# A change to a kernel

A Trainium2 kernel in raw Bass. Each change is traced through the code before it is run; then its result is given, and at the end why.

## The inputs

From the reference program:

~~~python
D_MODEL = 1024
BATCH = 1
SEQ = 256
DEPTH = 1
ATT_HEAD_DIM = 128
ATT_HEADS = 8
ATT_WIDTH = ATT_HEADS * ATT_HEAD_DIM
MOBA_BLOCK = 256
MOBA_TOPK = 3
MOBA_QCHUNK = 64
REL_BUCKETS = 32
REL_MAX_DIST = 2048
MLSTM_HEADS = 4
MLSTM_WIDTH = D_MODEL
MLSTM_HEAD_DIM = MLSTM_WIDTH // MLSTM_HEADS
MLSTM_CHUNK = 64
QKV_BLOCK = 4
CONV_WIDTH = 4
MIX_WIDTH = ATT_WIDTH + MLSTM_WIDTH
IN_COLS = 4 * ATT_WIDTH + 2 * MLSTM_WIDTH
RMS_EPS = 1e-6
LN_EPS = 1e-5
_first_inputs = first_inputs
_narrow_inputs = first_inputs
CHUNK = 64
Q_BLOCK = 128
HEAD_DIM = 64
N_DIFF_HEADS = 4
N_SB_HEADS = 8
DIFF_WIDTH = N_DIFF_HEADS * 2 * HEAD_DIM
SB_WIDTH = N_SB_HEADS * HEAD_DIM
MIX_WIDTH_2 = DIFF_WIDTH + SB_WIDTH
IN_WIDTH = 3 * MIX_WIDTH_2
D_FF = 4 * D_MODEL
ROPE_THETA = 10000.0
NORM_EPS = 1e-6
N_MOD = 6
DEPTH_3 = 2
MEM_LEN = 256
MEM_HEADS = 4
MEM_WIDTH = MEM_HEADS * HEAD_DIM
MIX_WIDTH_3 = D_MODEL
CONV_CH = MIX_WIDTH_3 - MEM_WIDTH
CONV_WIDTH_3 = 31
SWA_Q_HEADS = 12
WINDOW = 128
def setup_inputs(seed=0):
    out = dict(first_inputs(seed))
    for name, value in second_inputs(seed + 1).items():
        if name != "x":
            out[name + "_2"] = value
    for name, value in third_inputs(seed + 2).items():
        if name != "x":
            out[name + "_3"] = value
    return out
def setup_inputs(seed=0):
    import zlib
    import numpy as np
    out = dict(_drawn_inputs(seed))
    spreads = {}
    factors = {'mix_norm_g_2': 6.391,
     'lambda_q1_2': 3.499,
     'lambda_k1_2': 3.386,
     'lambda_k2_2': 3.326,
     'diff_subln_g_2': 3.196,
     'ffn_norm_g_2': 3.861,
     'mem_norm_g_3': 2.861,
     'mem_k_norm_g_3': 4.863,
     'cv_memq_norm_g_3': 5.591,
     'sw_k_norm_g_3': 2.979,
     'sw_memq_norm_g_3': 6.935}
    for name, (base, spread) in spreads.items():
        noise = np.random.default_rng([zlib.crc32(name.encode()), seed]).standard_normal(out[name].shape)
        drawn = base * np.exp(spread * noise) if base else spread * noise
        out[name] = jnp.asarray(drawn.astype(out[name].dtype))
    for name, factor in factors.items():
        out[name] = (out[name] * factor).astype(out[name].dtype)
    return out
~~~

## The kernel

This version passes the check below. Parts that the changes do not touch are left out, as marked.

~~~python
from contextlib import ExitStack
import numpy as np
import concourse.bass as bass
from concourse import mybir
F32 = mybir.dt.float32
F32R = mybir.dt.float32r
I32 = mybir.dt.int32
ALU = mybir.AluOpType
ACT = mybir.ActivationFunctionType
AX = mybir.AxisListType.X
P = 128
S = 256
NT = S // P
D = 1024
KC = D // P
# ... lines 16 to 32 left out
NEXP, FFE = 8, 3584
CAP, TILES = 96, 3
EXTRA = (2 * S) // (CAP + 1)
NROUND = NEXP + EXTRA
# ... lines 37 to 64 left out
def constants():
# ... lines 66 to 100 left out
    parts = {
# ... lines 102 to 107 left out
        "iota": np.broadcast_to(np.arange(P)[None, :], (P, P)), "lower": np.broadcast_to((j < e).reshape(1, 64), (P, 64)),
        "eid": np.broadcast_to(np.arange(8)[None, :], (P, 8)), "slots": np.broadcast_to(np.arange(8)[None, :], (P, 8)),
        "tok": p + P * np.arange(NT)[None, :] - S, "spare": p + S,
        "quads": np.concatenate([4 * (S + 32 * np.arange(TILES)[None, :] + p % 32) + p // 32, p // 32], 1),
        "eps": np.broadcast_to(np.array([[RMS_EPS, LN_EPS]]), (P, 2)),
    }
    at, out, n = {}, [], 0
    parts = {k: parts[k] for k in EARLY + tuple(k for k in parts if k not in EARLY)}
    for k, a in parts.items():
        at[k] = (n, n + a.shape[1])
# ... lines 118 to 122 left out
        self.name, self.sem, self.val, self.base = name, sem, val, base
class Count:
    def __init__(self, known=None):
        self.known, self.seen, self.n, self.sems = known, {}, {}, {}
        self.loop, self.start, self.per = None, {}, {}
    def sem(self, name):
        if name not in self.sems:
            self.sems[name] = self.make(name)
        return self.sems[name]
    def enter(self, r):
        self.loop, self.start = r, dict(self.n)
    def leave(self, again=False):
# ... lines 135 to 139 left out
        self.loop = None
    def value(self, name, v):
        per = self.known.per.get(name, 0) if self.known else 0
        return v if self.loop is None or per == 0 else self.loop * per + v
    def sig(self, name, *key, by=1):
        self.n[name] = self.n.get(name, 0) + by
        self.seen[(name,) + key] = self.n[name]
        return Signal(name, self.sem(name), self.value(name, self.n[name]), self.n[name])
    def at(self, name, *key):
        v = self.known.seen[(name,) + key] if self.known else 1
        return self.sem(name), self.value(name, v)
# ... lines 151 to 207 left out
def program(nc, A, out, const_at, known=None, upto=9):
# ... lines 209 to 212 left out
    with ctx:
# ... lines 214 to 221 left out
        def C(name, n=0):
            a, b = const_at[name]
            v = consts[:, a:b]
            return v.rearrange("p (a b) -> p a b", a=n) if n else v
        ident, ones = C("ident"), C("ones")
# ... lines 227 to 229 left out
        xres = sb("xres", NT, D)
# ... lines 231 to 299 left out
        with ExitStack() as phase:
# ... lines 301 to 303 left out
            gated = (sm("gated_0", TILES, 512), sm("gated_1", TILES, 384))
            actT = (sm("actT_0", TILES, 16, 32), sm("actT_1", TILES, 12, 32))
            ey, hg = sm("ey", TILES, 256), sm("hg", KC, CAP)
            Pm, rows_q = sm("Pm", NT, CAP), sm("rows_q", TILES, 256)
            gate_of, target = sm("gate_of", TILES), sm("target", TILES)
            targeti, nexti = sm("targeti", TILES, dt=I32), sm("nexti", TILES, dt=I32)
            row_table, spares = sm("row_table", TILES, 2), sm("spares", NROUND + 1, 2)
            entry, placei = sm("entry", NT, 2, 2), sm("placei", NT, 2, dt=I32)
            room = sm("room", 512)
        ps = [ctx.enter_context(nc.psum_tensor(f"bank{i}", [P, 512], F32)) for i in range(4)]
# ... lines 314 to 317 left out
        xrows = nc.dram_tensor("xrows", (S + P, D), F32, kind="Internal").ap()
# ... lines 319 to 419 left out
        def everywhere(src, n):
            return bass.AP(tensor=src.tensor, offset=src.offset, ap=[[0, P], [1, n]])
        block = ctx.enter_context(nc.Block())
        @block.sync
        def _(sp):
            for t in range(NT):
                sp.dma_start(xres[:, t, :], A["x"].rearrange("a (t p) d -> p (a t) d", p=P)[:, t, :]).then_inc(c.sem(f"x_in{t}"), 16)
            for dst, src in vload[0][1]:
                sp.dma_start(dst, src).then_inc(c.sem("vrows_in0"), 16)
            def piece(key, *loads):
# ... lines 430 to 433 left out
                if n >= RING:
                    name, v = W.known.freed[n - RING] if W.known else ("piece_used", 1)
                    sp.wait_ge(c.sem(name), v)
                for dst, src in loads:
                    sp.dma_start(dst(ring[:, s, :]), src).then_inc(c.sem(f"landed{s}"), 16)
# ... lines 439 to 457 left out
            for i, g in enumerate(B1_ORDER):
# ... lines 459 to 461 left out
                if i == 1:
                    sp.dma_start(consts[:, 2 * P:n_early], A["consts"][:, 2 * P:n_early]).then_inc(c.sem("consts_in"), 16)
                    for x in range(1, 4):
                        for dst, src in vload[x][1]:
                            sp.dma_start(dst, src).then_inc(c.sem(f"vrows_in{x}"), 16)
                    sp.dma_start(wif[:, :, :], A["w_if"][0].rearrange("(k p) n -> p k n", p=P)).then_inc(c.sem("wif_in"), 16)
                    sp.dma_start(brow[0:1, :], A["b_if"]).then_inc(c.sem("wif_in"), 16)
                if i == 5:
                    sp.dma_start(consts[:, n_early:], A["consts"][:, n_early:]).then_inc(c.sem("late_in"), 16)
                columns("ada", A["ada_w_2"][0], 512 * ADA[i])
                if i == 0:
                    for m, name in enumerate(("wq_m", "wk_m", "wv_m")):
                        sp.dma_start(wraw[:, 8 * m:8 * m + 8, :], A[name][0].rearrange("(k n) i o -> (n i) k o", k=8))\
# ... lines 475 to 487 left out
                for k in (3, 0, 1, 2):
                    chunk_rows("cv_out", A["cv_w_out_3"][0], k)
                ffn("dn", gate=A["cv_w_gate_3"][0], up=A["cv_w_up_3"][0], down=A["cv_w_down_3"][0])
            if upto >= 4:
                v = A["sw_w_in_3"][0].rearrange("(k p) n -> p k n", p=P)
                for g in range(2):
                    for h in range(2):
                        piece(("sw_in", g, h),
                              *((shaped(4, 512, P * x + H64 * y, P * x + H64 * (y + 1)),
                                 v[:, 4 * h:4 * h + 4, 384 * g + 192 * y + H64 * x:384 * g + 192 * y + H64 * (x + 1)])
                                for x in range(3) for y in range(2)),
                              (shaped(4, 512, 384), v[:, 4 * h:4 * h + 4, 768 + P * g:768 + P * (g + 1)]))
                columns("sw_in", A["sw_w_in_3"][0], 1024)
                for k in range(4):
                    chunk_rows("sw_out", A["sw_w_out_3"][0], k)
            if upto >= 5:
                W.first = W.n
                gate, up = (A[f"sw_we_{x}_3"].rearrange("a e (p k) n -> (a e) p k n", p=P) for x in ("gate", "up"))
                down = A["sw_we_down_3"].rearrange("a e f n -> (a e) f n")
                def expert(e):
                    for j, (name, k) in enumerate(ROUND_PIECES):
                        i, half = j % XSLOTS, int(name[-1])
                        for q in range(4):
                            sp.wait_ge(*(c.at(f"x_used{q}", j - XSLOTS) if j >= XSLOTS else c.before(f"x_used{q}", j + len(ROUND_PIECES) - XSLOTS)))
                        if j < RING:
                            name_, v = W.known.freed[W.first + j - RING] if W.known else ("piece_used", 1)
                            sp.wait_ge(c.sem(name_), v)
                        elif j < XSLOTS:
                            sp.wait_ge(*J.full("aO", SW_PAIRS + SM_PAIRS - 1))
                            if j == XSLOTS - 1:
                                sp.wait_ge(*c.at("piece_used", "so", 3))
                        if name[:4] == "down":
                            f0 = half * XWIDE[0]
                            src = down[e, f0:f0 + XWIDE[half], :].rearrange("(p r) n -> p (r n)", p=P)[:, k * XWIDE[half]:(k + 1) * XWIDE[half]]
                        else:
                            src = (gate if name[:4] == "gate" else up)[e, :, k, half * XWIDE[0]:half * XWIDE[0] + XWIDE[half]]
                        sp.dma_start(xslot(i)[:, 0:XWIDE[half]], src).then_inc(c.sem(xlanded(i)[0]), 16)
                with sp.Fori(0, NEXP) as r:
                    c.loop = r
                    expert(r)
                    c.loop = None
                sp.wait_ge(*c.at("rounds_ready"))
                n_rounds = sp.value_load(ridi[0:1, 15:16], min_val=NEXP, max_val=NROUND)
                with sp.If(n_rounds > NEXP):
                    with sp.Fori(NEXP, n_rounds) as r:
                        e = sp.value_load(ridi[0:1, bass.ds(r, 1)], min_val=0, max_val=NEXP - 1)
# ... lines 534 to 545 stand in the diff
            sp.wait_ge(c.sem("out_stored"), 32 * NT)
        @block.tensor
        def _(pe):
            mm = nc.tensor.matmul
            def landed(key):
                s, v = W.known.landing[key] if W.known else (0, 16)
                pe.wait_ge(c.sem(f"landed{s}"), v if c.loop is None else c.loop * 96 + v)
                return ring[:, s, :]
            def chunks(name, col, cols=512):
                if cols == 256:
                    v = landed((name, col, 0)).rearrange("p (k n) -> p k n", k=KC)
                    return [v[:, k, :] for k in range(KC)], [(name, col, 0)]
                w = []
                for h in range(2):
                    v = landed((name, col, h)).rearrange("p (k n) -> p k n", k=4)
                    w += [v[:, k, :] for k in range(4)]
                return w, [(name, col, 0), (name, col, 1)]
            def done(last, *key):
                s = J.filled(*key)
                last.then_inc(s.sem, 1)
                return s
            def free(keys, signal):
                for k in keys:
                    W.free(k, signal)
            def turn(stage, src, n=KC, qs=None):
                for q in qs or range(n // 2):
                    b = J.fill(pe, stage, q)
                    for j in range(2):
                        for t in range(NT):
                            last = nc.tensor.transpose(ps[b][:, j * S + t * P:j * S + (t + 1) * P],
                                                       src[:, t, (2 * q + j) * P:(2 * q + j + 1) * P], ident)
                    done(last, stage, q)
            def keep_busy(n):
                for _ in range(n):
                    mm(acc[0][:, 0:S], ident, C("upto", 2)[:, 0, :], start=True, stop=True)
            def turn_x(stage, idle=(0, 0)):
                banks = [J.fill(pe, stage, q) for q in range(KC // 2)]
                for t in range(NT):
                    for _ in range(idle[t]):
                        mm(ps[banks[-1]][:, P:S], ident, ones, start=True, stop=True)
                    for k in range(KC):
                        if k % 4 == 0:
                            pe.wait_ge(*c.at("normed", stage, 2 * t + k // 4))
                        last = nc.tensor.transpose(ps[banks[k // 2]][:, k % 2 * S + t * P:k % 2 * S + (t + 1) * P],
                                                   nrm[:, t, k * P:(k + 1) * P], ident)
                        if t == NT - 1 and k % 2:
                            done(last, stage, k // 2)
            def turned(stage, n=4):
                for q in range(n):
                    pe.wait_ge(*J.emptied(stage, q))
# ... lines 596 to 695 left out
            def head_rms(stage, *qs):
                for q in qs:
                    pe.wait_ge(*c.at("squares", stage, q))
                    b = J.fill(pe, stage, q)
                    done(mm(ps[b][:, :], C("half"), hsq[:, q % 2, :], start=True, stop=True), stage, q)
# ... lines 701 to 706 left out
            for t in range(NT):
                pe.wait_ge(c.sem(f"x_in{t}"), 16)
                for k in range(KC):
                    last = nc.tensor.transpose(ps[banks[k // 2]][:, k % 2 * S + t * P:k % 2 * S + (t + 1) * P],
                                               xres[:, t, k * P:(k + 1) * P], ident)
# ... lines 712 to 771 left out
            done(mm(ps[b][0:HEADS1, 0:511], relb[0:33, :], C("rel")[0:33, :], start=True, stop=True), "rel")
# ... lines 773 to 801 left out
            done(mm(ps[b][0:8, 0:S], brow[0:1, 0:8], C("upto", 2)[0:1, 0, :], start=False, stop=True), "gates")
# ... lines 803 to 811 left out
            for k in range(NT):
                mm(ps[b][0:MH, 0:S], gl[:, k, 4:8], C("upto", 2)[:, k, :], start=(k == 0), stop=(k == 1))
# ... lines 814 to 817 left out
            for t in range(NT):
                for k in range(t + 1):
                    last = mm(ps[b][:, t * 4:t * 4 + 4], C("upto", 2)[:, k, t * P:(t + 1) * P], gl[:, k, 4:8],
# ... lines 821 to 826 left out
            for i in range(MH + 1):
                if i < MH:
                    b = J.fill(pe, "mA", i)
                    for t, col, nk in T384:
                        last = mm(ps[b][:, col:col + nk * P], C("hsel", MH)[0:MH, i, :], aT[0:MH, 0:nk * P], start=True, stop=True)
# ... lines 832 to 903 left out
            def stick_sums(i):
                pe.wait_ge(*c.at("log1m_ready", i))
                for h in (2 * i, 2 * i + 1):
                    l1 = sz[i % 3][:, h % 2, :]
                    b = J.fill(pe, "sbs", h)
                    mm(ps[b][:, 0:S], C("after"), l1[:, 0:S], start=True, stop=False)
                    mm(ps[b][:, P:S], ones, l1[:, S:S + P], start=False, stop=True)
                    done(mm(ps[b][:, S:S + P], C("after"), l1[:, S:S + P], start=True, stop=True), "sbs", h)
# ... lines 912 to 918 left out
            def rotate(q):
                pe.wait_ge(*c.at("wide_free", 3 + q // 2, q % 2))
                b = J.fill(pe, "rot", q)
                done(mm(ps[b][:, :], C("rot"), (kraw if q >= 2 else qraw)[:, q % 2, :], start=True, stop=True), "rot", q)
# ... lines 923 to 1247 left out
            def rms_rows(g):
                b = J.fill(pe, "swr", g)
                for x in range(4):
                    if x % 2 == 0:
                        pe.wait_ge(*c.at("sw_squares", 2 * g + x // 2))
                    last = mm(ps[b][0:8, 0:S], C("pick")[:, 6 - 2 * x:14 - 2 * x], swsq[2 * g + x // 2][:, x % 2 * S:x % 2 * S + S],
                              start=(x == 0), stop=(x == 3))
                if g:
                    pe.wait_ge(*c.at("sw_squares", 4))
                    for x in range(2):
                        last = mm(ps[b][H64:H64 + 8, 0:S], C("pick")[:, 6 - 2 * x:14 - 2 * x], swsq[0][:, x * S:x * S + S], start=(x == 0), stop=(x == 1))
                done(last, "swr", g)
            def rms_spread(g):
                pe.wait_ge(*c.at("rms_rows", g))
                for y in range(2 + g):
                    b, rows = J.fill(pe, "swb", g, y), slice(0, 8) if y < 2 else slice(H64, H64 + 8)
                    for j in range(2):
                        last = mm(ps[b][:, j * S:(j + 1) * S], C("rows8", 4)[rows, 2 * (y % 2) + j, :], rms8[rows, g, :], start=True, stop=True)
# ... lines 1266 to 1370 left out
            for t in range(NT):
                for k in range(t + 1):
                    mm(ps[b][:, t * 8:t * 8 + 8], C("before", 2)[:, k, t * P:(t + 1) * P], rt[:, 1, k, :], start=(k == 0), stop=(k == t))
# ... lines 1374 to 1389 left out
            def expert_round(r, again):
                c.enter(r)
                def came(j):
                    name, base = xlanded(j % XSLOTS)
                    pe.wait_ge(c.sem(name), c.loop * 96 + base + 32 * (j // XSLOTS + 1))
                    return xslot(j % XSLOTS)
                def wide_sums(name, half):
                    n = XWIDE[half] // 4
                    for k in range(KC):
                        j = ROUND_PIECES.index((f"{name}{half}", k))
                        w = came(j)
                        for x in range(TILES):
                            for q in range(4):
                                last = mm(wide_banks[half][x][32 * q:32 * q + 32, 0:n], hg[:, k, 32 * x:32 * x + 32], w[:, n * q:n * (q + 1)],
                                          start=(k == 0), stop=(k == KC - 1))
                                if x == TILES - 1:
                                    last.then_inc(c.sig(f"x_used{q}", j).sem, 1)
                def down_sums(half):
                    n = XWIDE[half] // 512
                    pe.wait_ge(*c.at("gated_turned", half))
                    for p in range(4):
                        j = ROUND_PIECES.index((f"down{half}", 2 * p))
                        w = [came(j), came(j + 1)]
                        for i in range(n):
                            for x in range(TILES):
                                for q in range(4):
                                    piece, at_ = divmod((4 * i + q) * 256, XWIDE[half])
                                    o = (acc[2][32 * q:32 * q + 32, 256 * x:256 * x + 256] if x < 2 else acc[3][32 * q:32 * q + 32, 0:256])
                                    last = mm(o, actT[half][:, x, n * p + i, :], w[piece][:, at_:at_ + 256],
                                              start=(half + p + i == 0 and x != 1), stop=(half == 1 and p == 3 and i == n - 1 and x != 0))
                                    if x == TILES - 1 and i in (1, n - 1):
                                        last.then_inc(c.sig(f"x_used{q}", j + (i > 1)).sem, 1)
                pe.wait_ge(*c.before("rows_turned", "next"))
                wide_sums("gate", 0)
                wide_sums("gate", 1)
                for x in range(TILES):
                    pe.wait_ge(*c.at("gate_taken", 0, x))
                wide_sums("up", 0)
                for x in range(TILES):
                    pe.wait_ge(*c.at("gate_taken", 1, x))
                wide_sums("up", 1)
                pe.wait_ge(*c.at("ey_ready"))
                down_sums(0)
                down_sums(1)
                c.leave(again)
            for r in range(NEXP - 1):
                expert_round(r, True)
            pe.wait_ge(*c.at("rounds_ready"))
            n_rounds = pe.value_load(ridi[0:1, 15:16], min_val=NEXP, max_val=NROUND)
# ... lines 1439 to 1444 stand in the diff
                s = s or c.sig("act_step")
                ins.then_inc(s.sem, 1)
                act.wait_ge(s.sem, s.val)
            def go(ins, s):
                ins.then_inc(s.sem, 1)
            f = nc.scalar.activation
            act.dma_start(consts[:, 0:2 * P], A["consts"][:, 0:2 * P]).then_inc(c.sem("ident_in"), 16)
            act.dma_start(relb[0:32, :], A["rel_bias"]).then_inc(c.sem("rel_in"), 16)
            act.wait_ge(*c.at("exponent"))
            do(f(st[:, 62:63], st[:, 63:64], ACT.Sqrt))
            act.wait_ge(c.sem("x_in1"), 16)
            do(f(nrm[:, 1, :], xres[:, 1, :], ACT.Square, accum_out=st[:, 1:2]))
            act.wait_ge(*c.at("squares_v", "pre"))
            for t in range(NT):
                do(f(st[:, 2 + t:3 + t], st[:, t:t + 1], ACT.Sqrt, scale=1.0 / D, bias=st[:, 63:64]), c.sig("root", "pre", t))
            def copy(dst, key, cols=512, lo=0, rows=slice(0, P), func=ACT.Copy):
                act.wait_ge(*J.full(*key))
                do(f(dst, ps[J.bank(*key)][rows, lo:lo + cols], func), J.free(*key))
            def pair(buf, q):
                return buf[:, 2 * q:2 * q + 2, :].rearrange("p a b -> p (a b)")
            def exps(stage, i, segs, buf, sink=None):
                act.wait_ge(*c.at("max_ready", stage, i))
                for t, col, nk in segs:
                    x = tile(stage)[:, buf, col:col + nk * P]
                    do(f(x, x, ACT.Exp, bias=smx[:, buf, t:t + 1], accum_out=smx[:, buf, 2 + t:3 + t]),
                       c.sig("exp_done", stage, i) if t == 1 and sink is None else None)
                if sink is not None:
                    for t in range(NT):
                        do(f(smx[:, buf, 6 + t:7 + t], sink, ACT.Exp, bias=smx[:, buf, t:t + 1]),
                           c.sig("exp_done", stage, i) if t == 1 else None)
            def probs_T(stage, h, segs, prev):
                if h >= 2:
                    act.wait_ge(*J.full(prev, h - 2))
                copy(probT[:, h % 2, 0:P * sum(nk for _, _, nk in segs)], (stage + "T", h), P * sum(nk for _, _, nk in segs))
            def head_rms(stage, raws, q0=0):
                for q, raw in enumerate(raws, q0):
                    if q >= 2:
                        act.wait_ge(*J.full(stage, q - 2))
                    do(f(hsq[:, q % 2, :], raw, ACT.Square), c.sig("squares", stage, q))
                    act.wait_ge(*J.full(stage, q))
                    if q >= 2:
                        act.wait_ge(*c.at("head_normed", stage, q - 2))
                    do(f(rsw[:, q % 2, :], ps[J.bank(stage, q)][:, :], ACT.Sqrt, scale=1.0 / H64, bias=C("eps")[:, 0:1]),
                       J.free(stage, q))
            def columns_of(g):
                copy(vcol[:, g, 0:vload[g][0]], ("vec", g), vload[g][0])
# ... lines 1491 to 1499 left out
            act.dma_start(relrow.rearrange("p h n -> h p n"),
                          bass.AP(tensor=rel_rows.tensor, offset=rel_rows.offset, ap=[rel_rows.ap[0], [0, P], rel_rows.ap[1]]))\
# ... lines 1502 to 1549 left out
            for first, lo, n in ((255, 0, P), (127, P, S)):
                act.dma_start(relbias[:, :, lo:lo + n],
                              bass.AP(tensor=relrow.tensor, offset=first, ap=[[HEADS1 * 511 - 1, P], [511, HEADS1], [1, n]]))\
# ... lines 1553 to 1582 left out
            def roots(stage, *ts):
                s0 = 4 * NORMS.index(stage)
                for t in ts:
                    ss, r = st[:, s0 + t:s0 + t + 1], st[:, s0 + 2 + t:s0 + 3 + t]
                    for h in range(2):
                        act.wait_ge(*c.at("x_part", stage, 2 * t + h))
                        do(f(junk[:, 512:1024], xres[:, t, h * 512:(h + 1) * 512], ACT.Square, accum_out=ss))
                        if h == 0:
                            do(f(r, ss, ACT.Identity, scale=1.0 / D, bias=C("eps")[:, 0:1]))
# ... lines 1592 to 1631 left out
            for x in range(2 * NT):
# ... lines 1633 to 1637 left out
                else:
                    do(f(r, ss, ACT.Identity, scale=1.0 / D, bias=C("eps")[:, 0:1]))
# ... lines 1640 to 1834 left out
            do(f(smx[:, 0, 0:4], ps[J.bank("cvar")][:, 0:4], ACT.Sqrt, scale=1.0 / CONV, bias=C("eps")[:, 1:2]), J.free("cvar"))
# ... lines 1836 to 1862 left out
            def sw_root(g):
                act.wait_ge(*J.full("swr", g))
                for rows in (slice(0, 8), slice(H64, H64 + 8))[0:1 + g]:
                    do(f(rms8[rows, g, :], ps[J.bank("swr", g)][rows, 0:S], ACT.Sqrt, scale=1.0 / H64, bias=C("eps")[rows, 0:1]),
# ... lines 1867 to 1944 left out
            n_rounds = act.value_load(ridi[0:1, 15:16], min_val=NEXP, max_val=NROUND)
            wide_banks = (ps[0], ps[1], ps[2]), (ps[3], acc[0], acc[1])
            down_banks = (acc[2][:, 0:256], acc[2][:, 256:512], acc[3][:, 0:256])
            do(f(gated[0][:, 0, 0:1], ones[:, 0:1], ACT.Silu))
            with act.Fori(0, n_rounds) as r:
# ... lines 1950 to 1953 left out
                act.wait_ge(*c.before("rows_added", TILES - 1))
                act.wait_ge(*c.before("targets_set"))
                for x in range(TILES):
                    do(f(ey[:, x, :], down_banks[x], ACT.Copy, scale=gate_of[:, x:x + 1]), c.sig("ey_ready") if x == TILES - 1 else None)
                for half in range(2):
# ... lines 1959 to 1961 left out
                    for x in range(TILES):
                        do(f(gated[half][:, x, :], wide_banks[half][x][:, 0:n], ACT.Silu), c.sig("gate_taken", half, x))
                c.leave()
            c.loop = n_rounds - 1
            for q in range(4):
                act.wait_ge(*c.at(f"x_used{q}", last_piece))
            act.wait_ge(*c.at("rows_added", TILES - 1))
            act.wait_ge(*c.at("targets_set"))
            for x in range(TILES):
                do(f(ey[:, x, :], down_banks[x], ACT.Copy, scale=gate_of[:, x:x + 1]), c.sig("ey_last", x))
            c.loop = None
        @block.vector
        def _(dve):
            v = nc.vector
            def do(ins, s=None):
                s = s or c.sig("vec_step")
                ins.then_inc(s.sem, 1)
                dve.wait_ge(s.sem, s.val)
            def rep(ap, n):
                return bass.AP(tensor=ap.tensor, offset=ap.offset, ap=[ap.ap[0], [0, n], ap.ap[1]])
            def spread(ap, n):
                return bass.AP(tensor=ap.tensor, offset=ap.offset, ap=[ap.ap[0], ap.ap[1], [0, n]])
# ... lines 1984 to 2007 left out
            def logits(stage, i, segs, buf, scale, bias, slope=None, sink=None):
# ... lines 2009 to 2012 left out
                    do(v.tensor_scalar(x, b[:, 0:n], scale, None, ALU.mult), J.free(stage + "S", i))
                else:
                    do(v.scalar_tensor_tensor(x, b[:, 0:n], scale, bias, ALU.mult, ALU.add), J.free(stage + "S", i))
                if slope is not None:
                    do(v.scalar_tensor_tensor(x, C("dist"), slope, x, ALU.mult, ALU.add))
# ... lines 2018 to 2036 left out
            def add_sums(stage, into, last, gate=None):
                def add(t, h):
                    dve.wait_ge(*(c.at(*last) if t + h == 2 else c.at("sums", stage, 2 * t + h)))
                    x, a = xres[:, t, h * 512:(h + 1) * 512], acc[2 * t + h][:, :]
# ... lines 2041 to 2050 left out
            def scale_x(stage, t, h):
                r = st[:, 4 * NORMS.index(stage) + 2 + t:4 * NORMS.index(stage) + 3 + t]
                cs = slice(h * 512, (h + 1) * 512)
                do(v.tensor_scalar(nrm[:, t, cs], xres[:, t, cs], r, None, ALU.mult), c.sig("normed", stage, 2 * t + h))
# ... lines 2055 to 2120 left out
            do(v.tensor_tensor_reduce(junk[:, :], xres[:, 0, :], xres[:, 0, :], 1.0, 0.0, ALU.mult, ALU.add, st[:, 0:1]), c.sig("squares_v", "pre"))
# ... lines 2122 to 2176 left out
            for m in range(24):
                w = wraw[:, m, :]
                do(v.tensor_tensor(bd[:, m, :].rearrange("p (n o) -> p n o", o=4), rep(w, 32),
                                   C("block4").rearrange("p (n o) -> p n o", o=4), ALU.mult), c.sig("bd_ready") if m == 23 else None)
# ... lines 2181 to 2213 left out
            for i in range(MH + 1):
                if i < MH:
                    x = logit[:, i % 4, 0:384]
                    do(v.tensor_tensor(x, bank("mA", i)[:, 0:384], C("causal"), ALU.add), J.free("mA", i))
# ... lines 2218 to 2314 left out
            def post1(t, h):
# ... lines 2316 to 2320 left out
                do(v.tensor_tensor(xres[:, t, cs], xres[:, t, cs], nrm[:, t, cs], ALU.add), c.sig("x_part", "mix2", 2 * t + h))
# ... lines 2322 to 2330 left out
            earlier = rep(C("earlier"), 2)
            def rope(q):
# ... lines 2333 to 2335 left out
                do(v.tensor_tensor(a, x, rep(C("cos"), 2), ALU.mult))
                do(v.tensor_tensor(d, bank("rot", q)[:, :].rearrange("p (a b) -> p a b", a=2), rep(C("sin"), 2), ALU.mult), J.free("rot", q))
# ... lines 2338 to 2353 left out
            def diff_logits(h):
                for j in (2 * h, 2 * h + 1):
                    logits("d", j, T384, j % 6, H64 ** -0.5, C("chunk"))
# ... lines 2357 to 2463 left out
            def final2(t, h):
                x, r = xres[:, t, h * 512:(h + 1) * 512], st[:, 4 * NORMS.index("final2") + 2 + t:4 * NORMS.index("final2") + 3 + t]
# ... lines 2466 to 2704 left out
            do(v.tensor_copy(rid[:, 0:8], C("eid")))
# ... lines 2706 to 2709 left out
            def axes(ap, *dims):
                return bass.AP(tensor=ap.tensor, offset=ap.offset, ap=[ap.ap[0], *dims])
# ... lines 2712 to 2715 left out
            lower = axes(C("lower"), [0, NT], [8, 8], [1, 8])
            do(v.tensor_copy(flat(l), bank("logits")[:, 0:16]), J.free("logits"))
            do(v.tensor_tensor(above, others, mine, ALU.is_gt))
            do(v.tensor_tensor(below, others, mine, ALU.is_equal))
# ... lines 2720 to 2726 left out
            do(v.tensor_copy(targeti[:, :], C("quads")[:, 0:TILES]), c.sig("targets_set", "first"))
            def dispatch(at_, *name):
                for t in range(NT):
                    do(v.tensor_scalar(Pm[:, t, :], C("iota")[:, 0:CAP], pos[:, 0, t, at_], pos[:, 1, t, at_], ALU.is_equal, ALU.mult),
# ... lines 2731 to 2745 left out
            for l in range(2):
                more = level[:, 8 * l:8 * l + 8]
                do(v.tensor_scalar(more, count, float((l + 1) * CAP), None, ALU.is_gt))
                do(v.tensor_tensor(before_, rep(more, 8), C("lower").rearrange("p (e j) -> p e j", e=8), ALU.mult))
# ... lines 2750 to 2753 left out
                do(v.tensor_tensor(one[:, l, :, :], rep(rank, EXTRA), spread(C("slots")[:, 0:EXTRA], 8), ALU.is_equal))
                do(v.tensor_tensor(one[:, l, :, :], one[:, l, :, :], rep(more, EXTRA), ALU.mult))
            do(v.tensor_scalar(rid[:, 15:16], rid[:, 15:16], float(NEXP), None, ALU.add))
            do(v.tensor_tensor(either, one[:, 0, :, :], one[:, 1, :, :], ALU.add))
            do(v.tensor_tensor(named, either, rep(C("eid"), EXTRA), ALU.mult))
# ... lines 2759 to 2765 left out
            do(v.tensor_scalar(offset, offset, float(CAP), None, ALU.mult))
# ... lines 2767 to 2769 left out
            far = float(2 * NROUND * CAP)
            do(v.tensor_scalar(here, slot, 0.0, None, ALU.is_ge))
            do(v.tensor_tensor(here, here, chosen, ALU.mult))
            do(v.tensor_scalar(first, slot, float(CAP), None, ALU.is_lt))
            do(v.tensor_tensor(here, here, first, ALU.mult))
            do(v.tensor_scalar(at_r, rep(C("iota")[:, 0:NROUND], NT), float(CAP), None, ALU.mult))
            do(v.tensor_tensor(at_r, at_r, slot, ALU.add))
            do(v.tensor_tensor(place, at_r, here, ALU.mult))
            do(v.tensor_reduce(xtr[:, 4, 0:NT], place, AX, ALU.max))
            do(v.tensor_scalar(place, at_r, -far, None, ALU.add))
            do(v.tensor_tensor(place, place, here, ALU.mult))
            do(v.tensor_reduce(xtr[:, 5, 0:NT], place, AX, ALU.min))
            do(v.tensor_scalar(xtr[:, 5, 0:NT], xtr[:, 5, 0:NT], far, None, ALU.add))
            do(v.tensor_copy(placei[:, :, 0], xtr[:, 5, 0:NT]))
            do(v.tensor_copy(placei[:, :, 1], xtr[:, 4, 0:NT]))
            do(v.tensor_tensor(first, at_r, spread(xtr[:, 5, 0:NT], NROUND), ALU.is_equal))
            do(v.tensor_tensor(here, here, gate_r, ALU.mult))
            do(v.tensor_tensor(first, first, here, ALU.mult))
            do(v.tensor_reduce(entry[:, :, 0, 0], first, AX, ALU.add))
            do(v.tensor_reduce(entry[:, :, 1, 0], here, AX, ALU.add))
            do(v.tensor_tensor(entry[:, :, 1, 0], entry[:, :, 1, 0], entry[:, :, 0, 0], ALU.subtract))
            for x in range(2):
                do(v.tensor_scalar(entry[:, :, x, 1], C("tok"), float(S), None, ALU.add), c.sig("entries_ready") if x else None)
            def name_rows(key):
                dve.wait_ge(*c.at("rows_loaded", key))
                do(v.tensor_scalar(target[:, :], row_table[:, :, 1], 4.0, C("quads")[:, TILES:TILES + 1], ALU.mult, ALU.add))
                do(v.tensor_copy(nexti[:, :], target[:, :]), c.sig("rows_named", key))
            name_rows("first")
            wide_banks = (ps[0], ps[1], ps[2]), (ps[3], acc[0], acc[1])
            n_rounds = dve.value_load(ridi[0:1, 15:16], min_val=NEXP, max_val=NROUND)
            with dve.Fori(0, n_rounds) as r:
                c.enter(r)
                dve.wait_ge(*c.at("rows_added", TILES - 1))
                do(v.tensor_copy(gate_of[:, :], row_table[:, :, 0]))
                do(v.tensor_copy(targeti[:, :], nexti[:, :]), c.sig("targets_set"))
                name_rows("next")
                for half in range(2):
                    n = XWIDE[half] // 4
                    for q in range(4):
                        dve.wait_ge(*c.at(f"x_used{q}", ROUND_PIECES.index((f"up{half}", KC - 1))))
                    for x in range(TILES):
                        dve.wait_ge(*c.at("gate_taken", half, x))
                        do(v.tensor_tensor(gated[half][:, x, :], gated[half][:, x, :], wide_banks[half][x][:, 0:n], ALU.mult))
                        do(v.transpose(actT[half][:, x, :, :], gated[half][:, x, :].rearrange("p (i c) -> p c i", i=32)),
                           c.sig("gated_turned", half) if x == TILES - 1 else None)
                dve.wait_ge(*c.at("rows_in", TILES - 1))
                for x in range(TILES):
                    do(v.transpose(hg[:, :, 32 * x:32 * x + 32], rows_q[:, x, :].rearrange("p (i k) -> p k i", i=32)),
# ... lines 2818 to 2823 stand in the diff
            def do(ins, s=None):
                s = s or c.sig("pool_step")
                ins.then_inc(s.sem, 1)
                pool.wait_ge(s.sem, s.val)
            def rstd(stage, src, dst, n, width, eps=RMS_EPS):
                do(g.tensor_scalar(dst, src, 1.0 / width, eps, ALU.mult, ALU.add))
                do(g.tensor_tensor(dst, dst, half_c[:, 0:n], ALU.pow), c.sig("rstd", *stage))
            def norm(stage):
                s0 = 4 * NORMS.index(stage)
                for t in range(NT):
                    pool.wait_ge(*c.at("squares_v", stage, t))
                    rstd((stage, t), st[:, s0 + t:s0 + t + 1], st[:, s0 + 2 + t:s0 + 3 + t], 1, D)
            def rep4(ap):
                return bass.AP(tensor=ap.tensor, offset=ap.offset, ap=[ap.ap[0], [0, 4], ap.ap[1]])
            xquads = xrows.rearrange("r (q n) -> (r q) n", q=4)
            pool.wait_ge(*c.at("exponent"))
            pool.wait_ge(*c.at("moments"))
            pool.dma_start(gm, everywhere(A["ada_b_2"][:, 2 * D:3 * D], D)).then_inc(c.sem("gates_bias_in"), 16)
            var = cmp[:, 1, 1:1 + 4 * MH:2]
            do(g.tensor_scalar(var, var, LN_EPS, None, ALU.add))
            do(g.tensor_tensor(var, var, half_c[:, 0:2 * MH], ALU.pow), c.sig("rstd", "mlstm"))
            pool.wait_ge(*J.full("ada", ADA[9]))
            pool.dma_start(gf, everywhere(A["ada_b_2"][:, 5 * D:6 * D], D)).then_inc(c.sem("gates_bias_in"), 16)
            if upto < 2:
                return
            pool.wait_ge(*c.at("x_part", "mix2", 3))
            pool.dma_start(wide[:, :], everywhere(A["final_norm_g_2"], D)).then_inc(c.sem("final_gain_in"), 16)
            for x in range(2):
                pool.wait_ge(*c.at("squares_v", "subln", x))
                rstd(("subln", x), st[:, 44 + 4 * x:48 + 4 * x], st[:, 52 + 4 * x:56 + 4 * x], 4, P)
            if upto >= 3:
                pool.wait_ge(*c.at("normed", "ffn2", 3))
                pool.dma_start(memx, A["mem_3"].rearrange("a (t p) d -> p (a t) d", p=P)).then_inc(c.sem("mem_in"), 16)
                norm("mem")
            if upto < 3:
                return
            if upto < 4:
                return
            pool.wait_ge(*c.at("normed", "sw", 3))
            pool.dma_start(wide[:, :], everywhere(A["sw_ffn_norm_g_3"], D)).then_inc(c.sem("moe_gain_in"), 16)
            for x in (rms8[:, 1, :], *swk_rows, *memk_rows):
                do(g.memset(x, 0.0), c.sig("rows_cleared") if x is swk_rows[1] else None)
            for x in range(2):
                for y in range(2):
                    rows = slice(H64 * y, H64 * (y + 1))
                    do(g.tensor_copy(memk_rows[x][rows, y, :], memkT[rows, x, :]), c.sig("memory_rows") if x + y == 2 else None)
            pool.wait_ge(c.sem("late_in"), 16)
            for h in range(SWAH):
                do(g.tensor_scalar(swbias[h], C("reach"), -(2.0 ** (-8.0 * (h + 1) / SWAH)) * H64 ** 0.5, 0.0, ALU.mult, ALU.add),
                   c.sig("sw_bias") if h == SWAH - 1 else None)
            if upto < 5:
                return
            pool.wait_ge(*c.at("normed", "moe", 3))
            do(g.memset(junk[:, :], 0.0))
            do(g.memset(spares[:, :, 0], 0.0))
            spare = C("spare")
            do(g.tensor_copy(spares[:, :, 1], bass.AP(tensor=spare.tensor, offset=spare.offset, ap=[spare.ap[0], [0, NROUND + 1]])))
            pool.dma_start(slot_rows.rearrange("(r s) n -> s r n", s=CAP), spares[0:CAP, :, :]).then_inc(c.sem("rows_stored"), 16)
            for rows in (hrows, xrows):
                pool.dma_start(rows[S:S + P, :], junk[:, :]).then_inc(c.sem("rows_stored"), 16)
            pool.dma_start(xrows[0:S, :].rearrange("(t p) d -> p t d", p=P), xres[:, :, :]).then_inc(c.sig("rows_added", "first", by=16).sem, 16)
            pool.wait_ge(*c.at("gained"))
            pool.dma_start(hrows[0:S, :].rearrange("(t p) d -> p t d", p=P), nrm[:, :, :]).then_inc(c.sem("rows_stored"), 16)
            pool.wait_ge(c.sem("rows_stored"), 64)
            pool.wait_ge(*c.at("rows_added", "first"))
            hquads = hrows.rearrange("r (q n) -> (r q) n", q=4)
            by_round = slot_rows.rearrange("(r x t) n -> r t x n", r=NROUND + 1, x=TILES)
            def load_rows(at_, key):
                for q in range(4):
                    last = pool.dma_start(row_table[32 * q:32 * q + 32, :, :], by_round[at_, :, :, :].rearrange("a t x n -> (a t) x n"))
                    last.then_inc(c.sig("rows_loaded", key, by=16).sem, 16)
            pool.wait_ge(*c.at("entries_ready"))
            for t in range(NT):
                for x in range(2):
                    g.indirect_dma_start(slot_rows, bass.IndirectOffsetOnAxis(ap=placei[:, t, x:x + 1], axis=0), entry[:, t, x, :], None)\
                        .then_inc(c.sem("entries_stored"), 16)
            pool.wait_ge(c.sem("entries_stored"), 64)
            load_rows(slice(0, 1), "first")
            pool.wait_ge(*c.at("rounds_ready"))
            n_rounds = pool.value_load(ridi[0:1, 15:16], min_val=NEXP, max_val=NROUND)
            with pool.Fori(0, n_rounds) as r:
                c.enter(r)
                pool.wait_ge(*c.at("ey_ready"))
                pool.sem_inc(c.sem("sums_asked"), 1)
                for x in range(TILES):
                    g.indirect_dma_start(xquads, bass.IndirectOffsetOnAxis(ap=targeti[:, x:x + 1], axis=0), ey[:, x, :], None, compute_op=ALU.add)\
                        .then_inc(c.sig("rows_added", x, by=16).sem, 16)
                pool.wait_ge(*c.at("targets_set"))
                load_rows(bass.ds(r + 1, 1), "next")
                pool.wait_ge(*c.at("rows_named", "next"))
                pool.sem_inc(c.sem("rows_asked"), 1)
                for x in range(TILES):
                    g.indirect_dma_start(rows_q[:, x, :], None, hquads, bass.IndirectOffsetOnAxis(ap=nexti[:, x:x + 1], axis=0))\
# ... lines 2917 to 2926 stand in the diff
NORMS = ["pre", "post1", "mix2", "ffn2", "mem", "final2", "cv", "cvf", "sw", "moe"]
_INS = ["x", "rel_bias", "g_pre", "g_post", "w_in", "conv_w", "conv_b", "wq_m", "wk_m", "wv_m", "w_if", "b_if", "mh_norm",
        "skip", "w_out", "c_2", "ada_w_2", "ada_b_2", "mix_norm_g_2", "w_in_2", "lambda_q1_2", "lambda_k1_2",
        "lambda_q2_2", "lambda_k2_2", "diff_subln_g_2", "w_out_2", "ffn_norm_g_2", "w_ff1_2", "w_ff2_2",
        "final_norm_g_2", "mem_3", "mem_norm_g_3", "w_mem_kv_3", "mem_k_norm_g_3", "cv_attn_norm_g_3", "cv_w_in_3",
        "cv_b_glu_3", "cv_dw_w_3", "cv_dw_b_3", "cv_ln_g_3", "cv_ln_b_3", "cv_memq_norm_g_3", "cv_w_out_3",
        "cv_ffn_norm_g_3", "cv_w_gate_3", "cv_w_up_3", "cv_w_down_3", "sw_attn_norm_g_3", "sw_w_in_3", "sw_q_norm_g_3",
        "sw_k_norm_g_3", "sw_sinks_3", "sw_memq_norm_g_3", "sw_w_out_3", "sw_ffn_norm_g_3", "sw_router_3",
        "sw_we_gate_3", "sw_we_up_3", "sw_we_down_3"]
def build(core, inputs, upto=9):
    table, const_at = constants()
    known = None
    for _ in range(2):
        nc = core()
        arrays, A = {"consts": table}, {}
        for name in _INS:
            arrays[name] = np.ascontiguousarray(inputs[name])
        for name, a in arrays.items():
            A[name] = nc.dram_tensor(f"in_{name}", a.shape, F32, kind="ExternalInput").ap()
        out = nc.dram_tensor("out_dram", (1, S, D), F32, kind="ExternalOutput").ap()
        known = program(nc, A, out, const_at, known, upto)
    return nc, {f"in_{name}": a for name, a in arrays.items()}
def kernel(**inputs):
    import concourse.bacc as bacc
    from concourse.bass_utils import run_bass_kernel_spmd
    nc, arrays = build(lambda: bacc.Bacc("TRN2", target_bir_lowering=False, num_devices=1), inputs)
    r = run_bass_kernel_spmd(nc, [arrays], core_ids=[0])
    return r.results[0]["out_dram"]
~~~

## The check

Each version is built for the chip and then run in the instruction-level simulator with its race detector on. The run must end, and the outputs must be finite and agree with the reference within bounds. A version can fail by a data race, a semaphore race, a deadlock, NaN or inf, wrong values, a read of memory that it has not written, or a refusal by the build. The simulator fills memory that was never written with NaN and refuses most reads of bytes that still belong to an earlier tile.

## Change 1, to the kernel above

~~~diff
--- before.py
+++ after.py
@@ -534,12 +534,12 @@
                         c.loop = r
                         expert(e)
                         c.loop = None
-                sp.wait_ge(c.sem("last_added"), 16 * TILES)
-                sp.dma_start(out.rearrange("a s d -> (a s) d"), xrows[0:S, :]).then_inc(c.sem("out_stored"), 16)
-                sp.wait_ge(c.sem("out_stored"), 16)
-                return
-            for h in range(2):
-                for t in range(NT):
+                c.loop = n_rounds - 1
+                sp.wait_ge(*c.at("rows_added", TILES - 1))
+                c.loop = None
+                sp.dma_start(xres[:, :, :], xrows[0:S, :].rearrange("(t p) d -> p t d", p=P)).then_inc(c.sem("x_back"), 16)
+            for t in range(NT):
+                for h in range(2):
                     sp.wait_ge(*c.at("x_ready", h, t))
                     sp.dma_start(out.rearrange("a (t p) d -> p (a t) d", p=P)[:, t, h * 512:(h + 1) * 512],
                                  xres[:, t, h * 512:(h + 1) * 512]).then_inc(c.sem("out_stored"), 16)
@@ -1439,6 +1439,15 @@
             with pe.Fori(NEXP - 1, n_rounds) as r:
                 expert_round(r, False)
             c.loop = None
+            pe.wait_ge(*c.at("tokens_marked"))
+            for x in range(TILES):
+                pe.wait_ge(*c.at("ey_last", x))
+                for t in range(NT):
+                    for q in range(4):
+                        last = mm(ps[2 * t + q // 2][:, 256 * (q % 2):256 * (q % 2) + 256], gated[0][32 * q:32 * q + 32, x, t * P:(t + 1) * P],
+                                  ey[32 * q:32 * q + 32, x, :], start=(x == 0 and q % 2 == 0), stop=(x == TILES - 1 and q % 2 == 1))
+                        if x == TILES - 1 and q % 2:
+                            last.then_inc(c.sig("last_placed", q // 2, t).sem, 1)
         @block.scalar
         def _(act):
             def do(ins, s=None):
@@ -2818,6 +2827,21 @@
                        c.sig("rows_turned", "next") if x == TILES - 1 else None)
                 c.leave()
             c.loop = None
+            do(v.tensor_copy(target[:, :], targeti[:, :]))
+            for t in range(NT):
+                token = gated[1][:, 0, t * P:(t + 1) * P]
+                do(v.tensor_scalar(token, C("iota"), 4.0, C("quads")[:, TILES:TILES + 1], ALU.mult, ALU.add))
+                if t:
+                    do(v.tensor_scalar(token, token, float(4 * P * t), None, ALU.add))
+            for x in range(TILES):
+                do(v.tensor_scalar(gated[0][:, x, 0:S], gated[1][:, 0, 0:S], target[:, x:x + 1], None, ALU.is_equal),
+                   c.sig("tokens_marked") if x == TILES - 1 else None)
+            dve.wait_ge(c.sem("x_back"), 16)
+            for t in range(NT):
+                for h in range(2):
+                    dve.wait_ge(*c.at("last_placed", h, t))
+                    do(v.tensor_tensor(xres[:, t, h * 512:(h + 1) * 512], xres[:, t, h * 512:(h + 1) * 512], ps[2 * t + h][:, :], ALU.add),
+                       c.sig("x_ready", h, t))
         @block.gpsimd
         def _(pool):
             g = nc.gpsimd
@@ -2917,10 +2941,6 @@
                         .then_inc(c.sig("rows_in", x, by=16).sem, 16)
                 c.leave()
             c.loop = None
-            for x in range(TILES):
-                pool.wait_ge(*c.at("ey_last", x))
-                g.indirect_dma_start(xquads, bass.IndirectOffsetOnAxis(ap=targeti[:, x:x + 1], axis=0), ey[:, x, :], None, compute_op=ALU.add)\
-                    .then_inc(c.sem("last_added"), 16)
         del block
     return c, J, W
 X_READY = {"dn": 3, "so": 4}
~~~

### Trace

1. The hunks in order.
- sync, line 534: the wait on `last_added`, the whole-tensor `xrows` to `out` store and the `return` go. In their place come a wait on `rows_added` with `c.loop = n_rounds - 1`, a DMA `xrows[0:S]` to `xres` (`x_back`), then four stores from `xres`, t outer and h inner, each behind `x_ready`.
- tensor, line 1439: 24 matmuls from `gated[0]` and `ey` into `ps[0..3]`; waits on `tokens_marked` and `ey_last`; increments on `last_placed`.
- vector, line 2818: `target` from `targeti`, token numbers in `gated[1][:, 0, 0:256]`, one-hot masks in `gated[0][:, x, 0:256]`, then four adds of `ps[2t+h]` into `xres`.
- gpsimd, line 2917: the last three accumulating scatters and `last_added` go.

2. Sync: is the `rows_added` total right? "first" adds 16 and each round adds 3 x 16 = 48. The value recorded for x = 2 in the traced round is 64. With loop = n_rounds - 1 the threshold is 48(n_rounds - 1) + 64 = 16 + 48 n_rounds, every increment there is. For n_rounds = 8 that is 400. The "first" copy and each round's three scatters share this semaphore, but the full total cannot be met by a part of them, so every scatter has landed before `xrows` is read. No accumulate into `xrows` remains after it. The read is ordered.

3. May `x_back` overwrite `xres`? The `xres` to `xrows` copy is the "first" part of the same total. Pool issued it after `normed("moe", 3)`, which follows the last `scale_x` reads. The overwrite is ordered behind those.

4. Stores: the vector block signals `x_ready` in the order t0h0, t0h1, t1h0, t1h1, that is 1, 2, 3, 4, and sync waits in that order. Four stores give 64, which matches `sp.wait_ge(c.sem("out_stored"), 32 * NT)`. This closes.

5. Mask arithmetic. `target` on partition p holds 4*row + p//32, since `name_rows` multiplies by 4 and adds the quads column. `token` is 4*iota + p//32, plus 512 for t = 1. Token 130 on quad 2 gives 8 + 2 + 512 = 522 = 4*130 + 2. Spare rows begin at 4*256 = 1024, above the largest token number 1023, so they match nothing. `gated[0]` has 512 columns and `gated[1]` 384, so 256 fit. The formula agrees with the removed scatter.

6. Accumulation flags. For t = 0 and x = 0: q = 0 writes `ps[0][:, 0:256]` with start=True, q = 1 writes `ps[0][:, 256:512]` without start. The first clears the bank's bits, so the second overwrites. Later x accumulate. On flags alone the sums come out as intended. The banks' earlier contents, the up sums, were consumed by the vector block before `tokens_marked`, so reuse is ordered.

7. PSUM and row tiles: do neighbouring matmuls collide? `gated[0][32 * q:32 * q + 32, x, ...]` has K = 32 starting at partition 32q, so q = 0 is on row tile 0 and q = 1 on row tile 32, by the start partition of the operand. Both write all 128 partitions of `ps[0]`, at different columns. The Trainium skill, on PSUM, says that two TensorE writes from different row tiles of one tiling mode into one bank and quadrant raise a collision, that software must keep them apart, and that PSUM is to be guarded by bank and quadrant, not by address. On TensorE it says matmuls in distinct row groups run concurrently, starting about 4 ns apart. No wait separates q = 0 from q = 1: the only waits are `tokens_marked` and `ey_last` per x. The same holds for q = 2 and q = 3 in `ps[1]`. By contrast `down_sums` uses full-height operands and writes different column tiles `32 * q:32 * q + 32`, which is permitted. This suspicion stays open as a PSUM bank conflict.

8. Vector block: do the waits inside `do` still guard? `do` without a signal uses `c.sig("vec_step")` and waits on `s.val`. `value` returns plain v when `self.loop is None`, otherwise `self.loop * per + v`. The new block stands after `c.loop = None`. The loop body is traced once but runs n_rounds times; it contains `vec_step` increments such as the `gate_of` copy and the multiplies. Let b be the count before the loop and k the count per round. `vec_step` truly stands at b + n_rounds*k after the loop, at least b + 8k. The first new `do` waits for about b + k + 1, unless the omitted body of `leave` changes n; it cannot fold in n_rounds, which is a register value. The scalar block's tail sets `c.loop = n_rounds - 1` for its waits on looped names, and the new sync code does so too; the vector tail does not.

9. Trips with numbers: take b = 1000, k = 10, n_rounds = 8. The semaphore stands at 1080. The `target` copy waits for 1011, the token write at t = 0 for 1012, t = 1 for 1013, its in-place add for 1014. All pass at once, before the instruction completes. Only new names escape: `tokens_marked`, `x_ready`, each with per = 0 and a true count.

10. What that leaves unordered. At t = 1, `do(v.tensor_scalar(token, C("iota"), 4.0, ...))` writes `gated[1][:, 0, 128:256]`, and `do(v.tensor_scalar(token, token, float(4 * P * t), ...))` reads it next with no effective wait. The x = 0 mask then reads `token` straight after that add. The Trainium skill, on VectorE, states that the pipeline drain does not make a same-engine read-after-write safe, with stale tails measured. Thus producer and consumer on the same bytes have no ordering. This happens for every n_rounds, since at least 8 rounds run.

11. Remaining places. `tokens_marked` rides on the last mask only; the waits of masks x = 0 and 1 are stale, but VectorE is a strict FIFO, so this adds little. `last_placed` is signalled on q = 1 and q = 3 at x = 2; matmuls complete in program order, so it covers the whole bank. `ey_last` has its own count 1, 2, 3 with per = 0. Scalar waits for `rows_added` before rewriting `ey`, so Pool's reads are done. No cycle: vector marks, tensor places, vector adds, sync stores.

12. Weighing. Values and counts across engines fit. Two faults of one kind stand. The first met is the stale `vec_step` guard on the in-place token add, certain on every schedule. The second is the row tiles sharing a bank. The forecast is a data race reported on `gated[1]` in the vector tail.

Verdict before the run: it fails with a data race (chance of passing: 8 in 100).

### Result

The version failed with a data race.

~~~text
RaceCondition: Single-core race (core 0)
READ(gated_1) without proper synchronization with prior op WRITE(gated_1) which is DVE instruction #1558, but this READ is only synchronized with DVE instructions through #1555.
Prior Instruction I-18751 : DVE TensorScalarPtr wait:S[vec_step]>=548 out=[dt.float32@gated_1_set+128:[[1152, 128], [1, 128]]] in=[dt.float32@consts_set+5391:[[5606, 128], [1, 128]], 4, dt.float32@consts_set+5605:[[5606, 128], [1, 1]]] op0=AluOpType.mult reverse0=False op1=AluOpType.add reverse1=False apply_transpose=False is_tensor_scalar_addr=False is_scalar_tensor_tensor=False is_tensor_tensor_scan=False negate_second_output=False  update:S[vec_step]++1
Current Instruction I-18753 : DVE TensorScalarPtr wait:S[vec_step]>=549 out=[dt.float32@gated_1_set+128:[[1152, 128], [1, 128]]] in=[dt.float32@gated_1_set+128:[[1152, 128], [1, 128]], 512] op0=AluOpType.add reverse0=False op1=AluOpType.bypass reverse1=False apply_transpose=False is_tensor_scalar_addr=False is_scalar_tensor_tensor=False is_tensor_tensor_scan=False negate_second_output=False  update:S[vec_step]++1
~~~

## Trying a fix

Steps 8 to 10 found it. #1558 is the prior write, `gated_1` at +128; the read is I-18753, whose `vec_step` wait, 549, omits the earlier rounds, and the read is synchronized only through #1555. The vector tail needs `c.loop = n_rounds - 1`, as the scalar tail has; that mends every tail step at once.

~~~diff
--- before.py
+++ after.py
@@ -2827,5 +2827,5 @@
                        c.sig("rows_turned", "next") if x == TILES - 1 else None)
                 c.leave()
-            c.loop = None
+            c.loop = n_rounds - 1
             do(v.tensor_copy(target[:, :], targeti[:, :]))
             for t in range(NT):
@@ -2843,4 +2843,5 @@
                     do(v.tensor_tensor(xres[:, t, h * 512:(h + 1) * 512], xres[:, t, h * 512:(h + 1) * 512], ps[2 * t + h][:, :], ALU.add),
                        c.sig("x_ready", h, t))
+            c.loop = None
         @block.gpsimd
         def _(pool):
~~~

Each tail wait on `vec_step` becomes (n_rounds - 1) times the count per round plus the traced count, which is the true total. `tokens_marked`, `last_placed` and `x_ready` have no increments in the loop, so their values stay plain. The risk is a fault that the race hid: step 7's unordered row tiles in one bank stay a hazard on the chip, and a check for them would fail this version. The values across engines fit, so a pass is likelier. Chance of passing: 80 in 100.

The patched version failed with a data race.

~~~text
PsumBankConflict: PSUM bank conflict (core 0): PE WRITE(bank0) and the earlier PE WRITE(bank0) both use PSUM bank 0, partitions 0-31, and nothing orders them: the earlier instruction is PE instruction #10347 and engine PE is only synchronized with PE instructions through #10346. PSUM collision: two Tensor Engine matmuls from different row tiles (stationary operands at SBUF partitions 0 and 32, tiling mode 32x128) write the same PSUM bank quadrant (partitions 0-127 and 0-127) without ordering. The PE array runs different row tiles of one tiling mode concurrently; on trn2 this is NRT error 1004 (PSUM_COLLISION) at 4 or more fp32 columns per matmul and silently wrong sums at 1-2 columns. Order the two with a semaphore wait, or put them on different banks. (neuron-cc's scheduler fences such pairs, in a pass concourse does not run; Tile serializes the accesses to each PSUM bank.)
[cut]
~~~

### A second try, on top of the first

The first fault is gone, and the open suspicion of step 7 now shows. Two PE writes to bank 0 come from row tiles whose stationary operands start at SBUF partitions 0 and 32: q = 0 and q = 1 of t = 0, instruction #10347 being the earlier. Both reach `ps[2 * t + q // 2]` with q // 2 = 0, over partitions 0-127, with no wait between. Queue order alone does not part row tiles. The pairs q = 2 and 3, and all of t = 1, share banks the same way. Each quad needs its own bank: `ps[q]` has 512 columns, enough for 256 of each t, so no extra wait or bank is needed. Each bank then completes only at t = 1, so the vector block must wait for that before reading it, and adds by quad.

~~~diff
--- before.py
+++ after.py
@@ -1445,8 +1445,8 @@
                 for t in range(NT):
                     for q in range(4):
-                        last = mm(ps[2 * t + q // 2][:, 256 * (q % 2):256 * (q % 2) + 256], gated[0][32 * q:32 * q + 32, x, t * P:(t + 1) * P],
-                                  ey[32 * q:32 * q + 32, x, :], start=(x == 0 and q % 2 == 0), stop=(x == TILES - 1 and q % 2 == 1))
-                        if x == TILES - 1 and q % 2:
-                            last.then_inc(c.sig("last_placed", q // 2, t).sem, 1)
+                        last = mm(ps[q][:, 256 * t:256 * t + 256], gated[0][32 * q:32 * q + 32, x, t * P:(t + 1) * P],
+                                  ey[32 * q:32 * q + 32, x, :], start=(x == 0 and t == 0), stop=(x == TILES - 1 and t == NT - 1))
+                        if x == TILES - 1 and t == NT - 1 and q % 2:
+                            last.then_inc(c.sig("last_placed", q // 2).sem, 1)
         @block.scalar
         def _(act):
@@ -2840,7 +2840,9 @@
             for t in range(NT):
                 for h in range(2):
-                    dve.wait_ge(*c.at("last_placed", h, t))
-                    do(v.tensor_tensor(xres[:, t, h * 512:(h + 1) * 512], xres[:, t, h * 512:(h + 1) * 512], ps[2 * t + h][:, :], ALU.add),
-                       c.sig("x_ready", h, t))
+                    dve.wait_ge(*c.at("last_placed", h))
+                    for q in (2 * h, 2 * h + 1):
+                        x = xres[:, t, 256 * q:256 * q + 256]
+                        do(v.tensor_tensor(x, x, ps[q][:, 256 * t:256 * t + 256], ALU.add),
+                           c.sig("x_ready", h, t) if q % 2 else None)
             c.loop = None
         @block.gpsimd
~~~

Every bank now takes one row tile only. Its first matmul, t = 0 at x = 0, clears the bits; t = 1 then overwrites its own columns, and later x accumulate. `last_placed` counts 1 and 2, each after both banks of its half are complete, so no vector read meets a write in its bank. `x_ready` still counts four in the same order. The risk is a fault elsewhere in the tail, such as ordering on `xres`, which the earlier stops may have hidden. Chance of passing: 85 in 100.

The patched version passed the check.

The run confirms both parts together, in the simulator and not on a chip; the earlier run had already shown the `vec_step` race gone. The patch cures both faults. That the first patch's thresholds are the true totals rests on `per`, which is set in lines left out; the runs bear it out. "Each quad needs its own bank" is too strong: the message also allows a semaphore wait. The t = 0 adds now wait for t = 1's matmuls, so that overlap goes. The closing `c.loop = None` was not tested alone.

## Why change 1 failed

Two rules decide this. The first comes from the code: `value` returns the bare traced count when `self.loop is None`, and otherwise `self.loop * per + v`. The kernel before the change had no vector work after its loop, so no `do` waited there on a bare count.

The second is a rule of PSUM. Row tiles of one tiling mode run concurrently, so writes by two of them into one bank and quadrant need a wait or an explicit drain between them, or separate banks, even at disjoint columns. Before the change, these additions were scatters from Pool and used no PSUM bank.

On a chip the first fault could let the in-place token add read stale values. The Trainium skill (VectorE) says the drain does not make a same-engine read-after-write safe, and measured stale tail columns.

The trace in hindsight. The forecast was right; steps 8 to 10 decided it, down to the in-place token add. The recounts hold: 48 × 7 + 64 = 400, 4 × 130 + 2 = 522, 24 matmuls. Step 8 left the omitted body of `leave` open; the constant waits in the message settle that the thresholds are not scaled by `n_rounds`. Step 11's "strict FIFO, so this adds little" leans on issue order; with the repaired waits it no longer matters. Step 7's suspicion was a real second fault: the run after the first patch reported it, hidden until then by the race. The patched version lacks it, since `ps[q]` gives each row tile its own bank.

To carry over. When instructions are added after a runtime loop whose body increments the same semaphore, check that each wait's threshold counts every trip, including the implicit waits of a helper such as `do`. When matmuls use operands at different start partitions, check also that no two row tiles of one tiling mode write one PSUM bank and quadrant without a wait or an explicit drain between them.
